# A change to a kernel

A Trainium2 kernel in Tile for eight cores. Each change is traced through the code before it is run; then its result is given, and at the end why.

## The inputs

From the reference program:

~~~python
D_MODEL = 1024
BATCH = 1
SEQ = 256
DEPTH = 2
DEC_BATCH = 1
DEC_SEQ = 512
PAST_LEN = 128
N_MIXERS = 2
D_FF = 2816
FFN_RESIDUAL_WEIGHT = 0.5
CONV_WIDTH = 31
CONV_HALF = CONV_WIDTH // 2
N_HEADS = 8
QK_NOPE_DIM = 128
QK_ROPE_DIM = 64
V_HEAD_DIM = 128
Q_LORA_RANK = 384
KV_LORA_RANK = 256
ROPE_THETA = 10000.0
Q_BLOCK = 128
NORM_EPS = 1e-6
kernel_name = 'hybrid_conformer_mla_encoder'
~~~

The reference program's inputs, by name, type and shape, before any split over the cores:

~~~text
x_prompt: bfloat16 [1, 256, 1024]
x_sample: bfloat16 [1, 512, 1024]
l0_ffn1_pre_g: bfloat16 [1024]
l0_ffn1_w_gate: bfloat16 [1024, 2816]
l0_ffn1_w_up: bfloat16 [1024, 2816]
l0_ffn1_w_down: bfloat16 [2816, 1024]
l0_ffn1_post_g: bfloat16 [1024]
l0_mix_pre_g: bfloat16 [1024]
l0_conv_w_pw1: bfloat16 [1024, 2048]
l0_conv_b_pw1: bfloat16 [2048]
l0_conv_w_dw: bfloat16 [31, 1024]
l0_conv_b_dw: bfloat16 [1024]
l0_conv_ln_g: bfloat16 [1024]
l0_conv_ln_b: bfloat16 [1024]
l0_conv_w_pw2: bfloat16 [1024, 1024]
l0_conv_b_pw2: bfloat16 [1024]
l0_mix_post_g: bfloat16 [1024]
l0_ffn2_pre_g: bfloat16 [1024]
l0_ffn2_w_gate: bfloat16 [1024, 2816]
l0_ffn2_w_up: bfloat16 [1024, 2816]
l0_ffn2_w_down: bfloat16 [2816, 1024]
l0_ffn2_post_g: bfloat16 [1024]
l1_ffn1_pre_g: bfloat16 [1024]
l1_ffn1_w_gate: bfloat16 [1024, 2816]
l1_ffn1_w_up: bfloat16 [1024, 2816]
l1_ffn1_w_down: bfloat16 [2816, 1024]
l1_ffn1_post_g: bfloat16 [1024]
l1_mix_pre_g: bfloat16 [1024]
l1_mla_w_dq: bfloat16 [1024, 384]
l1_mla_q_norm_g: bfloat16 [384]
l1_mla_w_uq: bfloat16 [384, 1536]
l1_mla_w_dkv: bfloat16 [1024, 320]
l1_mla_kv_norm_g: bfloat16 [256]
l1_mla_w_uk: bfloat16 [256, 1024]
l1_mla_w_uv: bfloat16 [256, 1024]
l1_mla_w_o: bfloat16 [1024, 1024]
l1_mix_post_g: bfloat16 [1024]
l1_ffn2_pre_g: bfloat16 [1024]
l1_ffn2_w_gate: bfloat16 [1024, 2816]
l1_ffn2_w_up: bfloat16 [1024, 2816]
l1_ffn2_w_down: bfloat16 [2816, 1024]
l1_ffn2_post_g: bfloat16 [1024]
~~~

## The kernel

This version passes the check below.

~~~python
import ml_dtypes
import numpy as np
import concourse.bass as bass
from concourse import mybir
BF = mybir.dt.bfloat16
F16 = mybir.dt.float16
F32 = mybir.dt.float32
I32 = mybir.dt.int32
ALU = mybir.AluOpType
ACTF = mybir.ActivationFunctionType
AX = mybir.AxisListType
MANUAL = {mybir.EngineType.PE, mybir.EngineType.Pool}
GROUPS = [list(range(8))]
C8 = ("core_a", "core_b", "hbm")
EPS = 1e-6
HS = 1.0 / 16.0
def input_shard_spec():
    spec = {}
    for p in ("l0_ffn1", "l0_ffn2", "l1_ffn1", "l1_ffn2"):
        spec[p + "_w_gate"] = (None, C8)
        spec[p + "_w_up"] = (None, C8)
        spec[p + "_w_down"] = (C8, None)
    spec["l0_conv_w_dw"] = (None, C8)
    spec["l0_conv_b_dw"] = (C8,)
    spec["l1_mla_w_uq"] = (None, C8)
    spec["l1_mla_w_uk"] = (None, C8)
    spec["l1_mla_w_uv"] = (None, C8)
    return spec
def _tables():
    t = {}
    t["ident"] = np.eye(128).astype(ml_dtypes.bfloat16)
    rot = np.zeros((128, 128), np.float32)
    for i in range(64):
        for a in (0, 64):
            for b in (0, 64):
                rot[a + i, b + i] = 1.0
    t["dup"] = rot
    rev = np.zeros((31, 31), np.float32)
    rev[np.arange(31), 30 - np.arange(31)] = 1.0
    t["rev"] = rev.astype(ml_dtypes.bfloat16)
    zz = np.zeros((128, 8, 240), np.float32)
    for g in range(8):
        for c in range(16):
            zz[g * 16 + c, g, 112 + c] = 1.0
    t["zz"] = zz.reshape(128, 8 * 240).astype(ml_dtypes.bfloat16)
    mk = np.zeros((128, 16), np.float32)
    mk[np.arange(128), np.arange(128) % 16] = 0.5
    t["mask"] = mk
    inv = 10000.0 ** (-np.arange(0, 64, 2, dtype=np.float32) / 64)
    pos = np.arange(512, dtype=np.float32)
    ang = pos[None, :] * inv.astype(np.float32)[:, None]
    cos, sin = np.cos(ang), np.sin(ang)
    tab = np.concatenate([cos, cos, sin, sin], 0).astype(np.float32)
    for nm, n in (("p", 32), ("s", 64)):
        tt = tab[:, : 8 * n].reshape(128, n, 8).transpose(0, 2, 1)
        tq = tab[:, : 8 * n].reshape(128, n // 32, 32, 8).transpose(0, 1, 3, 2)
        t["ropeq_" + nm] = np.ascontiguousarray(tq).reshape(128, 8 * n)
        t["ropek_" + nm] = np.ascontiguousarray(tt.transpose(1, 0, 2))
    return t
def kernel(tc, ins, outs):
    nc = tc.nc
    V, S, T, G = nc.vector, nc.scalar, nc.tensor, nc.gpsimd
    tabs = {k: nc.inline_tensor(v, name="tab_" + k) for k, v in _tables().items()}
    from contextlib import ExitStack
    with ExitStack() as es:
        cp = es.enter_context(tc.sbuf_pool(name="const", bufs=1))
        wk = es.enter_context(tc.sbuf_pool(name="work", bufs=2))
        pp = es.enter_context(tc.psum_pool(name="psum", bufs=1))
        def ps(shape, tag, bufs):
            return pp.tile(shape, F32, name=tag, tag=tag, bufs=bufs)
        def ps_gu(shape): return ps(shape, "gu", 3)
        def ps_y(shape): return ps(shape, "yy", 2)
        def ps_red(shape): return ps(shape, "red", 2)
        def ps_st(shape): return ps(shape, "st", 1)
        def ffnw_tile(nm):
            return cp.tile([128, 8704], BF, name=nm, tag="ffnw", bufs=2)
        xin = ffnw_tile("xin")[:, 0:6144].rearrange("p (t d) -> p t d", t=6)
        xs_src = ins["x_sample"][:, :, :].rearrange("o (t p) d -> p (o t) d", p=128)
        vec0 = cp.tile([8, 128], BF, name="vec0")
        ident = cp.tile([128, 128], BF, name="ident")
        nc.sync.dma_start(out=xin[:, 0:2, :], in_=xs_src[:, 0:2, :])
        nc.scalar.dma_start(out=vec0[:], in_=ins["l0_ffn1_pre_g"][:].rearrange("(m p) -> m p", p=128))
        nc.scalar.dma_start(out=ident[:], in_=tabs["ident"][:, :])
        nc.sync.dma_start(out=xin[:, 2:4, :], in_=xs_src[:, 2:4, :])
        vec1 = cp.tile([96, 128], BF, name="vec1")
        vec2 = cp.tile([64, 128], BF, name="vec2")
        col = {}
        def vload(tile, row, nm, rows):
            nc.sync.dma_start(out=tile[row:row + rows, :], in_=ins[nm][:].rearrange("(m p) -> m p", p=128))
        W = {}
        pend = []
        def ld(out, in_, key):
            pend.append((out, in_, key))
        DEP = mybir.DependencyInfo(mybir.DependencyClass.Sync, mybir.DependencyReason.DATA)
        def release(k, trig):
            for _ in range(k):
                if pend:
                    i = nc.sync.dma_start(out=pend[0][0], in_=pend[0][1])
                    del pend[0]
                    if trig is not None:
                        tc.add_manual_dep(i.ins, trig.ins.name, DEP, reason="dma turn")
        last_trig = [None]
        def need(key):
            ix = [i for i, e in enumerate(pend) if e[2] == key]
            if ix:
                release(ix[-1] + 1, last_trig[0])
        def load_ffn(p):
            w = ffnw_tile(p + "w")
            wg = w[:, 0:2816].rearrange("p (k f) -> p k f", k=8)
            wu = w[:, 2816:5632].rearrange("p (k f) -> p k f", k=8)
            wd = w[:, 5632:8704].rearrange("p (k f) -> p k f", k=3)
            ld(wg, ins[p + "_w_gate"][:, :].rearrange("(k p) f -> p k f", p=128), p)
            ld(wu, ins[p + "_w_up"][:, :].rearrange("(k p) f -> p k f", p=128), p)
            d = ins[p + "_w_down"]
            ld(wd[:, 0:2, :], d[0:256, :].rearrange("(k p) f -> p k f", p=128), p)
            ld(wd[0:96, 2, :], d[256:352, :], p)
            W[p] = (wg, wu, wd)
        load_ffn("l0_ffn1")
        release(2, None)
        nc.sync.dma_start(out=xin[:, 4:6, :], in_=ins["x_prompt"][:, :, :].rearrange("o (t p) d -> p (o t) d", p=128))
        pid = nc.sync.partition_id()
        x_p = ins["x_prompt"][:, :, :].rearrange("o (u r) d -> r (o u) d", r=8)
        x_s = ins["x_sample"][:, :, :].rearrange("o (u r) d -> r (o u) d", r=8)
        xrow = cp.tile([96, 1024], BF, name="xrow")
        nc.sync.dma_start(out=xrow[0:32, :], in_=x_p[bass.ds(pid, 1), :, :].rearrange("o u d -> (o u) d"))
        nc.sync.dma_start(out=xrow[32:96, :], in_=x_s[bass.ds(pid, 1), :, :].rearrange("o u d -> (o u) d"))
        release(99, None)
        r1 = 0
        for nm, rows in (("l0_ffn1_pre_g", 8), ("l0_ffn1_post_g", 8), ("l0_mix_pre_g", 8), ("l0_conv_b_pw1", 16),
                         ("l0_conv_ln_g", 8), ("l0_conv_ln_b", 8), ("l0_conv_b_pw2", 8), ("l0_mix_post_g", 8),
                         ("l0_ffn2_pre_g", 8), ("l0_ffn2_post_g", 8)):
            vload(vec1, r1, nm, rows)
            col[nm] = (0, r1, rows)
            r1 += rows
        r2 = 0
        for nm, rows in (("l1_ffn1_pre_g", 8), ("l1_ffn1_post_g", 8), ("l1_mix_pre_g", 8), ("l1_mix_post_g", 8),
                         ("l1_ffn2_pre_g", 8), ("l1_ffn2_post_g", 8), ("l1_mla_q_norm_g", 3), ("l1_mla_kv_norm_g", 2)):
            vload(vec2, r2, nm, rows)
            col[nm] = (1, r2, rows)
            r2 += rows
        def wtile(nm, key, k, f, t):
            t = t.rearrange("p (k f) -> p k f", k=k)
            src = ins[key][:, :].rearrange("(k p) f -> p k f", p=128)
            step = max(1, 2048 // f)
            for i in range(0, k, step):
                ld(t[:, i:min(i + step, k), :], src[:, i:min(i + step, k), :], key)
            return t
        w_dw = cp.tile([31, 128], BF, name="w_dw")
        nc.sync.dma_start(out=w_dw[:], in_=ins["l0_conv_w_dw"][:, :])
        bdw8 = cp.tile([8, 16], BF, name="bdw8")
        nc.sync.dma_start(out=bdw8[:], in_=ins["l0_conv_b_dw"][:].rearrange("(g c) -> g c", c=16))
        rev = cp.tile([31, 31], BF, name="rev")
        nc.sync.dma_start(out=rev[:], in_=tabs["rev"][:, :])
        zz = cp.tile([128, 8, 240], BF, name="zz")
        nc.sync.dma_start(out=zz[:], in_=tabs["zz"][:, :].rearrange("p (g f) -> p g f", g=8))
        mask = cp.tile([128, 16], F32, name="mask")
        nc.sync.dma_start(out=mask[:], in_=tabs["mask"][:, :])
        dup = cp.tile([128, 128], F32, name="dup")
        nc.sync.dma_start(out=dup[:], in_=tabs["dup"][:, :])
        ropeq, ropek = {}, {}
        for nm, n in (("p", 32), ("s", 64)):
            ropeq[nm] = cp.tile([128, 8 * n], F32, name="ropeq" + nm)
            nc.sync.dma_start(out=ropeq[nm][:], in_=tabs["ropeq_" + nm][:, :])
            ropek[nm] = cp.tile([128, n], F32, name="ropek" + nm)
            nc.sync.dma_start(out=ropek[nm][:], in_=tabs["ropek_" + nm][bass.ds(pid, 1), :, :].rearrange("o p u -> (o p) u"))
        pw1 = wtile("pw1", "l0_conv_w_pw1", 8, 2048, cp.tile([128, 16384], BF, name="pw1", tag="pw1")[:])
        release(99, None)
        pw2 = wtile("pw2", "l0_conv_w_pw2", 8, 1024, cp.tile([128, 8192], BF, name="pw2", tag="pw2")[:])
        load_ffn("l0_ffn2")
        load_ffn("l1_ffn1")
        mw = cp.tile([128, 16384], BF, name="mlaw", tag="pw1")
        wdq = wtile("wdq", "l1_mla_w_dq", 8, 384, mw[:, 0:3072])
        wdkv = wtile("wdkv", "l1_mla_w_dkv", 8, 320, mw[:, 3072:5632])
        wuq = wtile("wuq", "l1_mla_w_uq", 3, 192, mw[:, 5632:6208])
        wuk = wtile("wuk", "l1_mla_w_uk", 2, 128, mw[:, 6208:6464])
        wuv = wtile("wuv", "l1_mla_w_uv", 2, 128, mw[:, 6464:6720])
        wo = wtile("wo", "l1_mla_w_o", 8, 1024, cp.tile([128, 8192], BF, name="wo", tag="pw2")[:])
        load_ffn("l1_ffn2")
        ones = cp.tile([128, 128], BF, name="ones")
        V.memset(ones[:], 1.0)
        ones16 = cp.tile([128, 128], F16, name="ones16")
        V.memset(ones16[:], 1.0)
        ones_r = cp.tile([1, 128], F32, name="ones_r")
        V.memset(ones_r[:], 1.0)
        eps_r = {}
        for D, sc in ((1024.0, 1.0), (1024.0, HS * HS), (384.0, 1.0), (256.0, 1.0)):
            eps_r[D, sc] = cp.tile([1, 64], F32, name="eps%d_%d" % (D, int(1 / sc)))
            V.memset(eps_r[D, sc][:], D * EPS * sc)
        xT = {"p": cp.tile([128, 8, 32], F32, name="xTp"), "s": cp.tile([128, 8, 64], F32, name="xTs")}
        gv = [cp.tile([128, 128], F32, name="gv%d" % i) for i in range(2)]
        gpre0 = cp.tile([128, 8], F32, name="gpre0")
        def own_rows():
            for h in range(2):
                pt = ps_y([128, 4, 96])
                for m in range(4):
                    T.matmul(pt[:, m, :], lhsT=xrow[:, (4 * h + m) * 128:(4 * h + m + 1) * 128], rhs=ident[0:96, 0:96], start=True, stop=True)
                S.activation(xT["p"][:, 4 * h:4 * h + 4, :], pt[:, :, 0:32], ACTF.Copy)
                V.tensor_copy(xT["s"][:, 4 * h:4 * h + 4, :], pt[:, :, 32:96])
        def vec_cols():
            for i, (vt, rows) in enumerate(((vec1, r1), (vec2, r2))):
                pt = ps_red([128, 128])
                T.matmul(pt[:, 0:rows], lhsT=vt[0:rows, :], rhs=ident[0:rows, 0:rows], start=True, stop=True)
                V.tensor_copy(gv[i][:, 0:rows], pt[:, 0:rows])
        def gvec(nm):
            i, r, rows = col[nm]
            return gv[i][:, r:r + rows]
        def bc_tok(vec, m, n):
            return vec.unsqueeze(2).to_broadcast([128, m, n])
        def bc_m(t, m, n):
            return t.unsqueeze(1).to_broadcast([128, m, n])
        def wt(shape, dt, tag, bufs=1):
            return wk.tile(shape, dt, name=tag, tag=tag, bufs=bufs)
        C2, K1, K0 = 0.3753038, -3.3351957143849575, 4.999704952909316
        def rsqrt(v, n, tag):
            y, t, u, q, r = (wt([128, n], F32, tag + z) for z in ("ry", "rt", "ru", "rq", "rr"))
            V.tensor_scalar(y[:].bitcast(I32), v.bitcast(I32), -0.5, 1597463007.0, op0=ALU.mult, op1=ALU.add)
            V.tensor_tensor(t[:], v, y[:], op=ALU.mult)
            V.tensor_tensor(u[:], t[:], y[:], op=ALU.mult)
            V.scalar_tensor_tensor(q[:], u[:], K1, u[:], op0=ALU.add, op1=ALU.mult)
            V.scalar_tensor_tensor(r[:], q[:], K0, y[:], op0=ALU.add, op1=ALU.mult)
            return r
        def sumsq(src, m, n, tag, eps):
            st = ps_st([128, n])
            T.matmul(st[:], lhsT=ones_r[:], rhs=eps_r[eps][:, 0:n], start=True, stop=False)
            sq = wt([128, m, n], BF, tag + "sq")
            S.activation(sq[:], src, ACTF.Square)
            for k in range(m):
                T.matmul(st[:], lhsT=ones[:], rhs=sq[:, k, :], start=False, stop=(k == m - 1))
            return st
        def post(x, y, gname, mult, esc, n, tag):
            st = sumsq(y, 8, n, tag, (1024.0, esc))
            yg = wt([128, 8, n], F32, tag + "yg")
            V.tensor_tensor(yg[:], y, bc_tok(gvec(gname), 8, n), op=ALU.mult)
            r = rsqrt(st[:], n, tag)
            t = wt([128, 8, n], F32, tag + "t")
            V.scalar_tensor_tensor(t[:], yg[:], mult * C2 * 32.0, bc_m(r[:], 8, n), op0=ALU.mult, op1=ALU.mult)
            V.tensor_tensor(x, x, t[:], op=ALU.add)
        def pre(x, gname, n, tag):
            st = sumsq(x, 8, n, tag, (1024.0, 1.0))
            xg = wt([128, 8, n], F32, tag + "yg")
            V.tensor_tensor(xg[:], x, bc_tok(gvec(gname), 8, n), op=ALU.mult)
            r = rsqrt(st[:], n, tag)
            xn = wt([128, 8, n], F16, tag + "xn")
            V.scalar_tensor_tensor(xn[:], xg[:], C2 * 32.0, bc_m(r[:], 8, n), op0=ALU.mult, op1=ALU.mult)
            return xn
        REL = 2
        def coll(out, in_, stream, whole, **kw):
            with tc.collective(replica_groups=GROUPS, shared_outs=[whole], sems=1, stream=stream) as cc:
                (recv,) = cc.sems
                inc = cc.remote_dma_broadcast_einops(out, in_, remote_sem=recv, **kw)
                cc.wait_inc(recv, inc, acquire=[whole])
                trig = cc.last_trigger
            last_trig[0] = trig
            release(REL, trig)
        MM = lambda cols: max(cols / 1950.0, 0.0262)
        NRM = 3.6
        xnT = cp.tile([128, 6144], F16, name="xnT", tag="pw2")
        xnT = {"s": xnT[:, 0:4096].rearrange("p (k t) -> p k t", k=8), "p": xnT[:, 4096:6144].rearrange("p (k t) -> p k t", k=8)}
        def first_norm(nm, seq, tiles):
            c = len(tiles)
            ss, y, t, u = (wt([128, c], F32, nm + z) for z in ("ry", "rt", "ru", "rq"))
            r = wt([128, c], F32, nm + "rr")
            for i, tt in enumerate(tiles):
                sq = wt([128, 1024], BF, nm + "ag", 1)
                if i % 2 == 0:
                    S.activation(sq[:], xin[:, tt, :], ACTF.Square, accum_out=ss[:, i:i + 1])
                else:
                    V.tensor_tensor_reduce(sq[:], xin[:, tt, :], xin[:, tt, :], 1.0, 0.0, ALU.mult, ALU.add, ss[:, i:i + 1])
            V.tensor_scalar(ss[:], ss[:], 1024.0 * EPS, None, op0=ALU.add)
            V.tensor_scalar(y[:].bitcast(I32), ss[:].bitcast(I32), -0.5, 1597463007.0, op0=ALU.mult, op1=ALU.add)
            V.tensor_tensor(t[:], ss[:], y[:], op=ALU.mult)
            V.tensor_tensor(u[:], t[:], y[:], op=ALU.mult)
            V.scalar_tensor_tensor(t[:], u[:], K1, u[:], op0=ALU.add, op1=ALU.mult)
            V.scalar_tensor_tensor(r[:], t[:], K0, y[:], op0=ALU.add, op1=ALU.mult)
            for i, tt in enumerate(tiles):
                dg = wt([128, 128], F16, "dg0", 2)
                V.tensor_scalar(dg[:], ident[:], r[:, i:i + 1], C2 * 32.0, op0=ALU.mult, op1=ALU.mult)
                t0 = (tt - (4 if seq == "p" else 0)) * 128
                for h in range(2):
                    pt = ps_y([128, 4, 128])
                    for m in range(4):
                        k = 4 * h + m
                        T.matmul(pt[:, m, :], lhsT=xin[:, tt, k * 128:(k + 1) * 128], rhs=dg[:], start=True, stop=True)
                    if h == 0:
                        V.tensor_tensor(xnT[seq][:, 0:4, t0:t0 + 128], pt[:], bc_tok(gpre0[:, 0:4], 4, 128), op=ALU.mult)
                    else:
                        for m in range(4):
                            S.activation(xnT[seq][:, 4 + m, t0:t0 + 128], pt[:, m, :], ACTF.Copy, scale=gpre0[:, 4 + m:5 + m])
                yield 0.9, 0
        def ffn(ck, p, u0, n, first=None):
            nm, seq = ck
            N = 8 * n
            x = xT[seq][:, :, u0:u0 + n]
            if first is None:
                xn = pre(x, p + "_pre_g", n, nm)
                yield 0.3, NRM
                ag = wt([128, 8, N], F16, nm + "ag", 1)
                coll(ag[:], xn[:].rearrange("p m f -> p (m f)"), nm, ag[:], repeat="R p f -> S p R f")
                yield 0, 2.9, None, 1
                agv = ag[:].rearrange("p r (k f) -> p k r f", k=8)
                src = lambda k: agv[:, k]
            else:
                yield from first_norm(nm, seq, first)
                yield 0, 1.0, None, 1
                src = lambda k: xnT[seq][:, k, 8 * u0:8 * u0 + N]
            need(p)
            wg, wu, wd = W[p]
            h = wt([128, 3, N], F16, nm + "h", 1)
            for t in range(3):
                fw = 128 if t < 2 else 96
                if 2 * N <= 512:
                    gu = ps_gu([128, 2, N])
                    ga, ua = gu[:, 0, :], gu[:, 1, :]
                else:
                    g1, g2 = ps_gu([128, N]), ps_gu([128, N])
                    ga, ua = g1[:], g2[:]
                for d, w in ((ga, wg), (ua, wu)):
                    for k in range(8):
                        T.matmul(d[0:fw, :], lhsT=w[:, k, t * 128:t * 128 + fw], rhs=src(k), start=(k == 0), stop=(k == 7))
                sg = wt([128, N], F32, "sg", 3)
                S.activation(sg[0:fw, :], ga[0:fw, :], ACTF.Silu)
                V.scalar_tensor_tensor(h[0:fw, t, :], sg[0:fw, :], HS, ua[0:fw, :], op0=ALU.mult, op1=ALU.mult)
                yield 16 * MM(N), 0, None, 1
            snd = wt([128, 8, 8, n], F16, nm + "snd", 1)
            sv = snd[:].rearrange("p s m f -> p m s f")
            q = 2 if 2 * N <= 512 else 1
            for mp in range(0, 8, 2 * q):
                ys = [ps_y([128, q, 8, n]) for _ in range(2)]
                def mm(i, j, ts):
                    m = mp + i * q + j
                    for t in ts:
                        fw = 128 if t < 2 else 96
                        T.matmul(ys[i][:, j, :, :], lhsT=wd[0:fw, t, m * 128:(m + 1) * 128], rhs=h[0:fw, t, :], start=(t == 0), stop=(t == 2))
                mm(0, 0, (0, 1))
                mm(1, 0, (0, 1))
                for i in range(2):
                    mm(i, 0, (2,))
                    for j in range(1, q):
                        mm(i, j, (0, 1, 2))
                    yv = ys[i][:] if first is None else ys[i][:].rearrange("p q s f -> p q (s f)").rearrange("p q (f s) -> p q s f", s=8)
                    if i == 0:
                        V.tensor_copy(sv[:, mp + i * q:mp + i * q + q], yv)
                    else:
                        S.activation(sv[:, mp + i * q:mp + i * q + q], yv, ACTF.Copy)
                last = mp + 2 * q == 8
                yield 6 * q * MM(N), 0.8 * last, None, not last
            rcv = wt([128, 8, N], F16, nm + "rcv", 1)
            coll(rcv[:], snd[:].rearrange("p s m f -> p s (m f)"), nm, rcv[:], rearrange="R p S f -> S p R f")
            yield 0, 2.9
            red = ps_red([128, 8, n])
            for r in range(8):
                T.matmul(red[:].rearrange("p m f -> p (m f)"), lhsT=ident[:], rhs=rcv[:, r, :], start=(r == 0), stop=(r == 7))
            yield 8 * MM(N), 0.6
            post(x, red[:], p + "_post_g", 0.5, HS * HS, n, nm)
            yield 0.3, NRM + 0.9
        convM = cp.tile([128, 8, 5, 128], BF, name="convM")
        bdw = cp.tile([128, 8], F32, name="bdw")
        def conv_setup():
            pt = ps_y([128, 64])
            T.matmul(pt[:, 0:31], lhsT=w_dw[:], rhs=rev[:], start=True, stop=True)
            wtr = cp.tile([128, 48], BF, name="wtr")
            V.memset(wtr[:], 0.0)
            V.tensor_copy(wtr[:, 8:39], pt[:, 0:31])
            b8 = cp.tile([8, 8, 16], BF, name="b8")
            V.tensor_copy(b8[:], bdw8[:].unsqueeze(1).to_broadcast([8, 8, 16]))
            pb = ps_y([128, 64])
            T.matmul(pb[:, 0:8], lhsT=b8[:].rearrange("g q c -> g (q c)"), rhs=ident[0:8, 0:8], start=True, stop=True)
            V.tensor_copy(bdw[:], pb[:, 0:8])
            E = cp.tile([128, 8, 40], F32, name="convE")
            pe = ps_y([128, 8, 40])
            for g in range(8):
                for p in range(8):
                    o = (7 - p) * 16
                    T.matmul(pe[:, g, :], lhsT=zz[:, g, o:o + 128], rhs=wtr[:, 7 - p:47 - p], start=(p == 0), stop=(p == 7))
            V.tensor_copy(E[:], pe[:])
            for g in range(8):
                G.tensor_tensor(convM[:, g, :, :].rearrange("p s (q c) -> p s q c", c=16),
                                  E[:, g, :].rearrange("p (s q) -> p s q", q=8).unsqueeze(3).to_broadcast([128, 5, 8, 16]),
                                  mask[:].unsqueeze(1).unsqueeze(1).to_broadcast([128, 5, 8, 16]), op=ALU.mult)
        cin = {}
        for nm, n in (("p", 32), ("s", 64)):
            cin[nm] = cp.tile([128, 8, n + 4], F16, name="cin" + nm)
            V.memset(cin[nm][:], 0.0)
        def conv(ck, u0, n, v0, nv):
            nm, seq = ck
            x = xT[seq][:, :, u0:u0 + n]
            xn = pre(x, "l0_mix_pre_g", n, nm)
            yield 0.3, NRM
            need("l0_conv_w_pw1")
            b1 = gvec("l0_conv_b_pw1")
            halves = []
            for o in (8, 0):
                pa = ps_gu([128, 8, n])
                for m in range(8):
                    for k in range(8):
                        T.matmul(pa[:, m, :], lhsT=pw1[:, k, (o + m) * 128:(o + m + 1) * 128], rhs=xn[:, k, :], start=(k == 0), stop=(k == 7))
                ta = wt([128, 8, n], F32, nm + ("t" if o else "yg"))
                V.tensor_tensor(ta[:], pa[:], bc_tok(b1[:, o:o + 8], 8, n), op=ALU.add)
                if o:
                    S.activation(ta[:], ta[:], ACTF.Tanh, scale=0.5)
                halves.append(ta)
                yield 64 * MM(n), 0
            h = wt([128, 8, n], F16, nm + "xn")
            V.scalar_tensor_tensor(h[:], halves[0][:], 1.0, halves[1][:], op0=ALU.add, op1=ALU.mult)
            yield 0, 1.1
            ci = cin[seq][:, :, 2 + u0:2 + u0 + n]
            coll(ci, h[:], nm, ci, rearrange="R (g c) S f -> S (R c) g f", sizes={"c": 16})
            done.add(nm + "_cin")
            yield 0, 1.9, ("A_cin" if nm == "B" else None)
            n = nv
            ci = cin[seq]
            pc = ps_gu([128, 8, n])
            for g in range(8):
                for s in range(5):
                    T.matmul(pc[:, g, :], lhsT=convM[:, g, s, :], rhs=ci[:, g, v0 + 4 - s:v0 + 4 - s + n], start=(s == 0), stop=(s == 4))
            cs = wt([128, 8, n], F16, nm + "xn")
            V.tensor_tensor(cs[:], pc[:], bc_tok(bdw[:], 8, n), op=ALU.add)
            yield 40 * MM(n), 0.6
            cr = wt([128, 8, n], F16, nm + "rcv", 1)
            coll(cr[:], cs[:], nm, cr[:], rearrange="R (S c) g f -> S (g c) R f", sizes={"c": 16})
            yield 0, 1.9
            x = xT[seq][:, :, v0:v0 + n]
            mu = ps_st([128, n])
            for k in range(8):
                T.matmul(mu[:], lhsT=ones16[:], rhs=cr[:, k, :], start=(k == 0), stop=(k == 7))
            mus = wt([128, n], F32, nm + "mu")
            V.tensor_scalar(mus[:], mu[:], 1.0 / 1024.0, None, op0=ALU.mult)
            d = wt([128, 8, n], F32, nm + "yg")
            V.tensor_tensor(d[:], cr[:], bc_m(mus[:], 8, n), op=ALU.subtract)
            yield 0.3, 1.6
            st = sumsq(d[:], 8, n, nm, (1024.0, 1.0))
            dg = wt([128, 8, n], F32, nm + "t")
            V.tensor_tensor(dg[:], d[:], bc_tok(gvec("l0_conv_ln_g"), 8, n), op=ALU.mult)
            r = rsqrt(st[:], n, nm)
            V.scalar_tensor_tensor(dg[:], dg[:], C2 * 32.0, bc_m(r[:], 8, n), op0=ALU.mult, op1=ALU.mult)
            V.tensor_tensor(dg[:], dg[:], bc_tok(gvec("l0_conv_ln_b"), 8, n), op=ALU.add)
            h2 = wt([128, 8, n], F16, nm + "xn")
            S.activation(h2[:], dg[:], ACTF.Silu)
            yield 0.3, NRM + 0.9
            need("l0_conv_w_pw2")
            yield from proj_post(x, h2, pw2, n, nm, "l0_mix_post_g", "l0_conv_b_pw2")
        def proj_post(x, h2, w, n, tag, gname, bname):
            py = ps_gu([128, 8, n])
            for m in range(8):
                for k in range(8):
                    T.matmul(py[:, m, :], lhsT=w[:, k, m * 128:(m + 1) * 128], rhs=h2[:, k, :], start=(k == 0), stop=(k == 7))
            y = py
            if bname is not None:
                y = wt([128, 8, n], F32, tag + "t")
                V.tensor_tensor(y[:], py[:], bc_tok(gvec(bname), 8, n), op=ALU.add)
            yield 64 * MM(n), 0.9
            post(x, y[:], gname, 1.0, 1.0, n, tag)
            yield 0.3, NRM + 0.9
        wuqr = cp.tile([128, 3, 128], BF, name="wuqr")
        wdkr = cp.tile([128, 8, 128], BF, name="wdkr")
        def mla_setup():
            need("l1_mla_w_uv")
            for dst, src, o in ((wuqr, wuq, 128), (wdkr, wdkv, 256)):
                V.tensor_copy(dst[:, :, 0:64], src[:, :, o:o + 64])
                V.tensor_scalar(dst[:, :, 64:96], src[:, :, o + 32:o + 64], -1.0, None, op0=ALU.mult)
                V.tensor_copy(dst[:, :, 96:128], src[:, :, o:o + 32])
        SC = float((128 + 64) ** -0.5)
        KN, VT, AL = {}, {}, {}
        for seq, c in (("p", 1), ("s", 2)):
            KN[seq] = wt([128, 256 * c], F16, "kn" + seq)
            VT[seq] = wt([128, 2 * c, 128], F16, "vt" + seq)
            AL[seq] = wt([128, c, 8, 6, 32], F16, "al" + seq)
        def mla(ck, ci, u0):
            nm, seq = ck
            n, N = 32, 256
            nc_ = 1 if seq == "p" else 2
            x = xT[seq][:, :, u0:u0 + n]
            xn = pre(x, "l1_mix_pre_g", n, nm)
            yield 0.3, NRM
            if "mla_setup" not in done:
                done.add("mla_setup")
                mla_setup()
            own = wt([128, 6, n], F16, nm + "own")
            pq = ps_gu([128, 6, n])
            for i in (5, 0, 1, 2, 3, 4):
                for k in range(8):
                    lw = wdq[:, k, i * 128:(i + 1) * 128] if i < 3 else (wdkv[:, k, (i - 3) * 128:(i - 2) * 128] if i < 5 else wdkr[:, k, :])
                    T.matmul(pq[:, i, :], lhsT=lw, rhs=xn[:, k, :], start=(k == 0), stop=(k == 7))
            kr2 = wt([128, n], F32, nm + "kr")
            V.tensor_tensor(kr2[:], pq[:, 5, :], ropek[seq][:, u0:u0 + n], op=ALU.mult)
            yield 48 * MM(n), 0.6
            pk = ps_st([128, n])
            T.matmul(pk[:], lhsT=dup[:], rhs=kr2[:], start=True, stop=True)
            V.tensor_copy(own[:, 5, :], pk[:])
            for a, b, gname, D in ((0, 3, "l1_mla_q_norm_g", 384.0), (3, 5, "l1_mla_kv_norm_g", 256.0)):
                m = b - a
                st = sumsq(pq[:, a:b, :], m, n, nm, (D, 1.0))
                cg = wt([128, 8, n], F32, nm + "yg")
                V.tensor_tensor(cg[:, 0:m, :], pq[:, a:b, :], bc_tok(gvec(gname), m, n), op=ALU.mult)
                r = rsqrt(st[:], n, nm)
                V.scalar_tensor_tensor(own[:, a:b, :], cg[:, 0:m, :], C2 * D ** 0.5, bc_m(r[:], m, n), op0=ALU.mult, op1=ALU.mult)
            yield 0.5, NRM + 2.4
            al = AL[seq][:, ci]
            alf = al.rearrange("p r k f -> p r (k f)")
            coll(alf, own[:].rearrange("p k f -> p (k f)"), nm, alf, repeat="R p f -> S p R f")
            yield 0, 2.5
            qn = wt([128, N], F16, nm + "qn")
            qr = wt([128, N], F16, nm + "qr")
            ckc = wt([128, 2, N], F16, nm + "h")
            V.tensor_copy(ckc[:].rearrange("p k (r f) -> p k r f", r=8), al[:, :, 3:5, :].rearrange("p r k f -> p k r f"))
            p1 = ps_gu([128, N])
            for k in range(2):
                T.matmul(p1[:], lhsT=wuk[:, k, :], rhs=al[:, :, 3 + k, :], start=(k == 0), stop=(k == 1))
            S.activation(KN[seq][:, ci * 256:ci * 256 + 256], p1[:], ACTF.Copy)
            pv = ps_y([128, 2, 128])
            for t in range(2):
                for k in range(2):
                    T.matmul(pv[:, t, :], lhsT=ckc[:, k, t * 128:(t + 1) * 128], rhs=wuv[:, k, :], start=(k == 0), stop=(k == 1))
            S.activation(VT[seq][:, 2 * ci:2 * ci + 2, :], pv[:], ACTF.Copy)
            done.add(nm + "_kv")
            p2 = ps_gu([128, N])
            for k in range(3):
                T.matmul(p2[:], lhsT=wuq[:, k, 0:128], rhs=al[:, :, k, :], start=(k == 0), stop=(k == 2))
            V.tensor_copy(qn[:], p2[:])
            p3 = ps_gu([128, N])
            for k in range(3):
                T.matmul(p3[:], lhsT=wuqr[:, k, :], rhs=al[:, :, k, :], start=(k == 0), stop=(k == 2))
            V.tensor_tensor(qr[:], p3[:], ropeq[seq][:, ci * 256:ci * 256 + 256], op=ALU.mult)
            yield 1.5, 0.6, {"P": None, "A": "B_kv", "B": "A_kv"}[nm]
            NK = 256 * nc_
            nt = NK // 128
            kn = KN[seq]
            kr = AL[seq][:, :, :, 5, :].rearrange("p c r f -> p (c r) f")
            pT = wt([128, nt, N], F16, nm + "snd")
            pes, dgs = [], []
            for t in range(2):
                sc = ps_gu([128, NK])
                T.matmul(sc[:], lhsT=qn[:, t * 128:(t + 1) * 128], rhs=kn[:], start=True, stop=False)
                T.matmul(sc[:], lhsT=qr[:, t * 128:(t + 1) * 128], rhs=kr, start=False, stop=True)
                mx = wt([128, 1], F32, nm + "mx", 2)
                V.reduce_max(mx[:], sc[:], axis=AX.X)
                ng = wt([128, 1], F32, nm + "nm", 2)
                V.tensor_scalar(ng[:], mx[:], -SC, None, op0=ALU.mult)
                pe = wt([128, NK], F16, seq + "pe", 2)
                sm = wt([128, 1], F32, nm + "sm", 2)
                S.activation(pe[:], sc[:], ACTF.Exp, bias=ng[:], scale=SC, accum_out=sm[:])
                ri = wt([128, 1], F32, nm + "ri", 2)
                V.reciprocal(ri[:], sm[:])
                dg = wt([128, 128], F16, seq + "dg", 2)
                V.tensor_scalar(dg[:], ident[:], ri[:], None, op0=ALU.mult)
                pes.append(pe)
                dgs.append(dg)
            yield 4 * MM(NK), 2.0
            for t in range(2):
                pt = ps_y([128, nt, 128])
                for j in range(nt):
                    T.matmul(pt[:, j, :], lhsT=pes[t][:, j * 128:(j + 1) * 128], rhs=dgs[t][:], start=True, stop=True)
                V.tensor_copy(pT[:, :, t * 128:(t + 1) * 128], pt[:])
                yield nt * MM(128), 0.7
            po = ps_gu([128, N])
            for j in range(nt):
                T.matmul(po[:], lhsT=VT[seq][:, j, :], rhs=pT[:, j, :], start=(j == 0), stop=(j == nt - 1))
            os_ = wt([128, 8, n], F16, nm + "xn")
            S.activation(os_[:].rearrange("p s f -> p (s f)"), po[:], ACTF.Copy)
            yield nt * MM(N), 0.5
            orr = wt([128, 8, n], F16, nm + "rcv")
            coll(orr[:], os_[:], nm, orr[:], rearrange="R p S f -> S p R f")
            yield 0, 1.9
            need("l1_mla_w_o")
            yield from proj_post(x, orr, wo, n, nm, "l1_mix_post_g", None)
        def store(ck, u0):
            nm, seq = ck
            xb = wt([128, 8, 32], BF, nm + "xn")
            V.tensor_copy(xb[:], xT[seq][:, :, u0:u0 + 32])
            row = wt([32, 1024], BF, nm + "snd")
            for h in range(2):
                pr = ps_y([32, 512])
                for m in range(4):
                    T.matmul(pr[:, m * 128:(m + 1) * 128], lhsT=xb[:, 4 * h + m, :], rhs=ident[:], start=True, stop=True)
                if h == 0:
                    V.tensor_copy(row[:, 0:512], pr[:])
                else:
                    S.activation(row[:, 512:1024], pr[:], ACTF.Copy)
            yield 0.5, 0.7
            full = cp.tile([32, 8, 1024], BF, name=nm + "full", tag={"P": "pw1", "A": "pw2", "B": "ffnw"}[nm], bufs=(2 if nm == "B" else 1))
            coll(full[:], row[:], nm, full[:], repeat="R p f -> S p R f")
            o = outs[0 if seq == "p" else 1]
            nc.sync.dma_start(out=o[0, u0 * 8:u0 * 8 + 256, :].rearrange("(u r) d -> u r d", r=8), in_=full[:])
            yield 0, 0
        done = set()
        def program(ck, ci, a, b, tiles):
            yield from ffn(ck, "l0_ffn1", *a, first=tiles)
            yield from conv(ck, *a, *b)
            yield from ffn(ck, "l0_ffn2", *b)
            yield from ffn(ck, "l1_ffn1", *b)
            yield from mla(ck, ci, b[0])
            yield from ffn(ck, "l1_ffn2", *b)
            yield from store(ck, b[0])
        def setup():
            own_rows()
            yield 1.0, 4.0
            vec_cols()
            yield 0.1, 0.5
            conv_setup()
            yield 0, 0
        CP, CA, CB = ("P", "p"), ("A", "s"), ("B", "s")
        progs = [setup(), program(CA, 0, (0, 34), (0, 32), (0, 1, 2)), program(CB, 1, (34, 30), (32, 32), (3,)),
                 program(CP, 0, (0, 32), (0, 32), (4, 5))]
        starts = [14.0, 0.0, 5.0, 11.0]
        pt = ps_red([128, 128])
        T.matmul(pt[:, 0:8], lhsT=vec0[:], rhs=ident[0:8, 0:8], start=True, stop=True)
        V.tensor_copy(gpre0[:], pt[:, 0:8])
        with tc.manual_schedule(engines=MANUAL):
            state = [[starts[i], None, i, g, 0] for i, g in enumerate(progs)]
            now = 0.0
            while state:
                can = [e for e in state if e[1] is None or e[1] in done]
                due = [e for e in can if e[0] <= now]
                if due:
                    e = min(due, key=lambda e: (e[4], e[2]))
                else:
                    e = min(can, key=lambda e: (e[0], e[2]))
                now = max(now, e[0])
                try:
                    step = next(e[3])
                except StopIteration:
                    state.remove(e)
                    continue
                now += step[0]
                e[0] = now + step[1]
                e[1] = step[2] if len(step) > 2 else None
                e[4] = step[3] if len(step) > 3 else 0
~~~

## The check

Each version is built for the chip and then run in the instruction-level simulator with its race detector on. The run must end, and the outputs must be finite and agree with the reference within bounds. A version can fail by a data race, a semaphore race, a deadlock, NaN or inf, wrong values, a read of memory that it has not written, or a refusal by the build. The simulator fills memory that was never written with NaN and refuses most reads of bytes that still belong to an earlier tile. Tile gives a tile its slot at its first write; tiles of one tag take their slots in the order in which the code first writes them, while other ready work may be reordered; a deadlock over slots is found when the kernel is built. The race detector takes semaphore waits and drains, with what follows from them, as order. Queue order serves between TensorE's matmuls and transposes, except in the row-tile case below; on another engine it does not order a compute instruction's write after an earlier compute instruction's read, whatever the distance. It also counts as data races, when nothing orders them, two engines on one PSUM bank and 32-partition quadrant, reads included; two matmuls from different row tiles of one tiling mode into one bank and quadrant; and two Pool instructions in which different Q7 cores both read or both write the same 16 partitions, the cores being counted from each operand's start partition. A wait on an engine's compute instruction covers its earlier compute instructions. Most reads of SBUF or PSUM bytes last written under another tensor's name are refused, padding included.

## Change 1, to the kernel above

~~~diff
--- before.py
+++ after.py
@@ -68,9 +68,8 @@
         pp = es.enter_context(tc.psum_pool(name="psum", bufs=1))
         def ps(shape, tag, bufs):
             return pp.tile(shape, F32, name=tag, tag=tag, bufs=bufs)
-        def ps_gu(shape): return ps(shape, "gu", 3)
-        def ps_y(shape): return ps(shape, "yy", 2)
-        def ps_red(shape): return ps(shape, "red", 2)
+        def ps_gu(shape): return ps(shape, "acc", 7)
+        ps_y = ps_red = ps_gu
         def ps_st(shape): return ps(shape, "st", 1)
         def ffnw_tile(nm):
             return cp.tile([128, 8704], BF, name=nm, tag="ffnw", bufs=2)
@@ -176,16 +175,22 @@
         wuv = wtile("wuv", "l1_mla_w_uv", 2, 128, mw[:, 6464:6720])
         wo = wtile("wo", "l1_mla_w_o", 8, 1024, cp.tile([128, 8192], BF, name="wo", tag="pw2")[:])
         load_ffn("l1_ffn2")
+        warm = cp.tile([1, 2], F32, name="warm")
+        V.memset(warm[:], 0.0)
+        S.activation(warm[:, 0:1], warm[:, 1:2], ACTF.Silu)
         ones = cp.tile([128, 128], BF, name="ones")
         V.memset(ones[:], 1.0)
         ones16 = cp.tile([128, 128], F16, name="ones16")
         V.memset(ones16[:], 1.0)
-        ones_r = cp.tile([1, 128], F32, name="ones_r")
-        V.memset(ones_r[:], 1.0)
-        eps_r = {}
-        for D, sc in ((1024.0, 1.0), (1024.0, HS * HS), (384.0, 1.0), (256.0, 1.0)):
-            eps_r[D, sc] = cp.tile([1, 64], F32, name="eps%d_%d" % (D, int(1 / sc)))
-            V.memset(eps_r[D, sc][:], D * EPS * sc)
+        eps_r = cp.tile([32, 64], F16, name="eps_r")
+        V.memset(eps_r[:], 1.1533203125)
+        eps_l = {}
+        for D, sc, K, l in ((1024.0, 1.0, 7, 1.2683868408203125e-4), (1024.0, HS * HS, 7, 1.2683868408203125e-4 * HS * HS),
+                            (384.0, 1.0, 19, 1.7523765563964844e-05), (256.0, 1.0, 7, 3.170967102050781e-05)):
+            assert abs(K * l * 1.1533203125 / (D * EPS * sc) - 1.0) < 1e-6
+            e = cp.tile([32, 128], BF, name="eps%d_%d" % (D, int(1 / sc)))
+            V.memset(e[:], l)
+            eps_l[D, sc] = e[0:K, :], eps_r[0:K, :]
         xT = {"p": cp.tile([128, 8, 32], F32, name="xTp"), "s": cp.tile([128, 8, 64], F32, name="xTs")}
         gv = [cp.tile([128, 128], F32, name="gv%d" % i) for i in range(2)]
         gpre0 = cp.tile([128, 8], F32, name="gpre0")
@@ -221,7 +226,7 @@
             return r
         def sumsq(src, m, n, tag, eps):
             st = ps_st([128, n])
-            T.matmul(st[:], lhsT=ones_r[:], rhs=eps_r[eps][:, 0:n], start=True, stop=False)
+            T.matmul(st[:], lhsT=eps_l[eps][0], rhs=eps_l[eps][1][:, 0:n], start=True, stop=False)
             sq = wt([128, m, n], BF, tag + "sq")
             S.activation(sq[:], src, ACTF.Square)
             for k in range(m):
@@ -601,7 +606,7 @@
         CP, CA, CB = ("P", "p"), ("A", "s"), ("B", "s")
         progs = [setup(), program(CA, 0, (0, 34), (0, 32), (0, 1, 2)), program(CB, 1, (34, 30), (32, 32), (3,)),
                  program(CP, 0, (0, 32), (0, 32), (4, 5))]
-        starts = [14.0, 0.0, 5.0, 11.0]
+        starts = [20.0, 0.0, 5.0, 16.0]
         pt = ps_red([128, 128])
         T.matmul(pt[:, 0:8], lhsT=vec0[:], rhs=ident[0:8, 0:8], start=True, stop=True)
         V.tensor_copy(gpre0[:], pt[:, 0:8])
~~~

### Trace

1. The diff, hunk by hunk.
   - Hunk 1: tags "gu" (3), "yy" (2) and "red" (2) become one tag "acc" with 7 slots; "st" stays at 1.
   - Hunk 2: a [1,2] F32 tile `warm`, one memset and one Silu. `ones_r` and the old `eps_r` tiles become one F16 `eps_r` [32,64] and four BF [32,128] tiles, kept as sliced operands in `eps_l`.
   - Hunk 3: the seed matmul of `sumsq` takes K rows of those.
   - Hunk 4: `starts` goes from [14, 0, 5, 11] to [20, 0, 5, 16], in the order setup, A, B, P.

2. PSUM space. Before, 3 + 2 + 2 + 1 = 8 banks; after, 7 + 1 = 8. The largest tiles, such as `ps_gu([128, 2, N])` at N = 256, hold 512 fp32, which is one 2 KiB bank. Each partition has 8 banks, so the space closes.

3. Does the merged tag make a cycle over slots? First writers of "acc" tiles are all matmuls, and PE is in `MANUAL`, so slots are taken in code order. Most tiles are released by V or S reads that need no later PE work. `red` in `post` is read by `S.activation(sq[:], src, ACTF.Square)` and by the `yg` multiply, neither of which needs a later matmul. The exception is `pq` in `mla`: its second norm needs the `sq` and `yg` slots, which the first norm frees only after `sumsq` matmuls placed after the yield. At most three `pq` tiles can be live, one a program. In the down projection two `ys` tiles are open together. Seven slots hold that if any free slot may be taken; the interleaving in the `mla` phase is too long to count here, and nothing printed forces a cycle. This place stays a small possibility.

4. Hunk 2, `warm`. `V.memset(warm[:], 0.0)` covers both columns before the Silu reads column 1 and writes column 0. The two columns are distinct bytes of one tile, and the memset is an ordered producer of both. It closes.

5. Hunk 2, the eps constants. 1.1533203125 is 1181/1024, exact in F16. For D = 1024: 7 × 1.2683868e-4 × 1.15332 = 1.024e-3, equal to D × EPS. For 384: 19 × 1.7523766e-5 × 1.15332 = 3.84e-4. For 256: 7 × 3.170967e-5 × 1.15332 = 2.56e-4. The HS case scales by 1/256, a power of two. The assert covers the products, and both operands are written in full by memsets.

6. Hunk 3. The stationary operand is `e[0:K, :]`, [K,128] BF; the moving one is `eps_r[0:K, 0:n]`, F16, n ≤ 34. Both start at partition 0 with the same K, so the row position agrees. The output [128, n] gets lhsT.T @ rhs, the K-row sum, with `start=True`; the later matmuls add to it. The Trainium skill's PSUM page gives exactly that: the first matmul clears the written-bits and overwrites, the rest accumulate. It closes.

7. Hunk 4. The loop at the end decides the code order in which generators emit, and dependencies follow that order. Who writes `gv` and `xT` before A's first `post`? Writers are `own_rows` (`xT`) in setup's first step and `vec_cols` (`V.tensor_copy(gv[i][:, 0:rows], ...)`) in its second, with `yield 1.0, 4.0` between. The question: is setup's second step taken before A reads `gvec("l0_ffn1_post_g")`?

8. The schedule by hand, with MM(272) = 0.13949 for A (n = 34) and MM(240) = 0.12308 for B (n = 30).
   - A's three norm tiles: now 0.9, 1.8, 2.7; then due at 3.7 with priority 1.
   - A gate t = 0: 16 × 0.13949 = 2.232, now 5.932.
   - B, due at 5 with priority 0: one norm tile, now 6.832; then due at 7.832 with priority 1.
   - A gates t = 1, 2: now 9.064, 11.295. P is not due until 16 and setup not until 20.
   - A down, q = 1, four steps of 0.837: now 12.132, 12.969, 13.806, 14.643. The last sets A due at 15.443, priority 0.
   - B gate t = 0: 1.969, now 16.612.
   - A (priority 0, index 1): emits the `rcv` collective, due at 16.612 + 2.9 = 19.512.
   - P: two norm tiles, now 17.512, 18.412; then due at 19.412, priority 1.
   - B gate t = 1: now 20.381.

9. Continuing. Setup is due (20) with index 0 and goes first: `own_rows()`, now 21.381, its next step due at 25.381. A is due (19.512): the `red` matmuls take 8 × 0.13949 = 1.116, now 22.497, and A is due at 23.097. Until then only B and P are due, both at priority 1; B has the lower index and runs gate t = 2, now 24.466. At 24.466 A is due with priority 0, and setup is not, since 25.381 > 24.466. So A resumes at `post(x, red[:], p + "_post_g", ...)`.

10. What that `post` reads. `xT["s"]` was written by `own_rows` and is fine. `V.tensor_tensor(yg[:], y, bc_tok(gvec(gname), 8, n), op=ALU.mult)` reads `gv[0][:, 8:16]`. The only writer of `gv` is `vec_cols`, emitted only when setup next resumes, after this read. The read therefore has no earlier write to depend on; the later copy would merely be ordered behind it.

11. Does the old `starts` have the same order? With 14 and 11, P's norm runs from 11.295 to 13.095, A's down steps reach 14.769, then setup runs `own_rows`, now 15.769, due at 19.769. A's remaining steps end at 17.443, due 18.243; B's gate ends at 19.412; A's collective makes it due at 22.312. B's next gate ends at 21.381, and setup then runs `vec_cols`, ahead of A's `red` and `post`. The margin existed there and is gone at 20.

12. Other first uses under the new times. `gpre0` is written before the loop from `vec0`, so `first_norm` is served. `convM` and `bdw` come from setup's third step, soon after 25.4; the conv of A reaches them only after a norm, two 64-matmul steps and a collective, so they are not the first concern.

13. Weighing. The eps seed, the warm-up and the bank count all close. A slot cycle on "acc" is only possible. The `gv` read is fixed by the loop's arithmetic, with about 0.9 of slack on the wrong side, on every build. The forecast is a read of memory never written: A's first `post` taking its gain from `gv[0]` before `vec_cols`, whether caught as an unwritten tile or surfacing as the NaN fill.

Verdict before the run: it reads memory that it has not written, or goes out of bounds (chance of passing: 5 in 100).

### Result

The version read memory that it had not written, or went out of bounds.

~~~text
concourse.bass_interp.WorkerFailure: Worker process crashed during simulation: 1 (exit code 1), 2 (exit code 1), 3 (exit code 1), 4 (exit code 1), 5 (exit code 1), 6 (exit code 1), 7 (exit code 1)
Worker 1 raised RuntimeError: Attempt to read data for sbuf tensor gv0_195 (id: 40) accessed memory that's uninitialized
(The other workers' errors are in this exception's `raised`, and on stderr.)
~~~

## Trying a fix

Steps 9 and 10 found it: worker 1's unwritten `gv0_195` is `gv[0]`, read in A's first `post` before `vec_cols` writes it. Emitting `vec_cols` in the same setup step as `own_rows` supplies that write and keeps the new `starts`.

~~~diff
--- before.py
+++ after.py
@@ -599,7 +599,6 @@
         def setup():
             own_rows()
-            yield 1.0, 4.0
             vec_cols()
-            yield 0.1, 0.5
+            yield 1.1, 4.0
             conv_setup()
             yield 0, 0
~~~

Setup's first step still runs at 20.381 and now writes both `gv` tiles before A's `post` near 24.57. `conv_setup` becomes due at 25.481 and runs near 26.34, while A's conv cannot start before 29.37, so `convM` and `bdw` are served. The "acc" slots see three or four short-lived tiles in a row, all evacuated without later matmuls. The remaining risk is the possible slot cycle around `pq`, which the first fault would have hidden. Chance of passing: 86 in 100.

The patched version passed the check.

The run confirms that no unwritten read is left in the simulator; the patched version was not run on a chip. The patch cures the fault. It gives up the separate turn of `vec_cols`, before which other programs could be emitted. By the code, calling `vec_cols` before the loop would also put the write first (not run). The forecast's cycle "which the first fault would have hidden" is wrong: the build finds slot deadlocks, and the failing version was already simulated.

## Why change 1 failed

The deciding rule comes from the code and the check's text: a read needs an earlier write in code order. Tile has no producer for it to wait for, and a copy emitted later is only ordered behind the read. Under the first kernel's starts the model clock emitted the copy before A's `red`. By the code, a chip would be harmed as well: A's gain would be whatever SBUF held (not run).

The trace in hindsight. Steps 8 to 10 decided it, and their times recount; so does step 11's account of the first kernel's starts. Step 3 is incomplete in calling `pq` the exception: the tag `seq + "pe"` has two slots that A and B share, so B's `sc` tiles can also wait for later matmuls, A's transposes that free those slots. Step 12's "soon after 25.4" is too early: in the failing version the loop emits `vec_cols` at 26.243 and `conv_setup` at 27.820, still before A's conv at 29.266 or later, so its conclusion stands. Step 3 left a slot cycle on "acc" open; the failing version reached simulation, so the build found no such cycle in its order, and the patched version, with the same tag, passes in its own. The pass also supports the eps seed of steps 5 and 6 in the simulator, though no run tested it alone. Step 13 left open how the fault would show; the message shows the refused read itself, not NaN in an output.

To carry over. When a change moves start times or yields in a loop that decides the order in which code is emitted, replay the loop and check that each setup write is emitted before the first read of its tile, since Tile orders a read only behind writes already emitted.
